# A change to a kernel

A Trainium2 kernel in raw Bass for eight cores. Each change is traced through the code before it is run; then its result is given, and at the end why.

## The inputs

From the reference program:

~~~python
D_MODEL = 1024
BATCH = 1
SEQ = 512
DEPTH = 1
BRANCH_WIDTH = D_MODEL // 2
A_DK = 64
A_DV = 2 * A_DK
A_HEADS = BRANCH_WIDTH // A_DV
A_QK = A_HEADS * 2 * A_DK
B_DK = 64
B_DV = 64
B_HEADS = BRANCH_WIDTH // B_DV
B_GROUPS = 2
B_HPG = B_HEADS // B_GROUPS
CMP_LEN = 32
CMP_STRIDE = 16
SLC_LEN = 64
SLC_TOPK = 16
WIN = 512
PHI_HIDDEN = 256
N_NSA_BRANCH = 3
C_WIDTH = BRANCH_WIDTH
C_WINDOWS = (2, 4, 8, 16)
C_GROUPS = len(C_WINDOWS)
C_GDIM = C_WIDTH // C_GROUPS
N_BRANCH = 3
Q_BLOCK = 128
EPS = 1e-6
NEG_INF = -1e30
BIG = 1e30
SPLIT_SIZES = (A_QK, A_QK, BRANCH_WIDTH, BRANCH_WIDTH,
               B_HEADS * B_DK, N_NSA_BRANCH * 2 * B_GROUPS * B_DK,
               B_HEADS * N_NSA_BRANCH, BRANCH_WIDTH,
               C_WIDTH, C_WIDTH,
               N_BRANCH * D_MODEL)
N_IN = sum(SPLIT_SIZES)
kernel_name = 'hybrid_diff_nsa_pool_block'
_drawn_inputs = setup_inputs
def setup_inputs(seed: int = 0) -> dict:
    key = jax.random.key(seed)
    ks = jax.random.split(key, 20)
    L, D = DEPTH, D_MODEL
    nrm = lambda k, shape, s: jax.random.normal(k, shape, jnp.float32) * s
    return {
        'x': nrm(ks[0], (BATCH, SEQ, D), 1.0),
        'norm_g': 1.0 + nrm(ks[1], (L, D), 0.1),
        'w_in': nrm(ks[2], (L, D, N_IN), D ** -0.5),
        'a_q_g': 1.0 + nrm(ks[3], (L, A_DK), 0.1),
        'a_k_g': 1.0 + nrm(ks[4], (L, A_DK), 0.1),
        'a_lam': nrm(ks[5], (L, 4, A_DK), 0.1),
        'a_subln_g': 1.0 + nrm(ks[6], (L, A_DV), 0.1),
        'b_q_g': 1.0 + nrm(ks[7], (L, B_DK), 0.1),
        'b_k_g': 1.0 + nrm(ks[8], (L, N_NSA_BRANCH, B_DK), 0.1),
        'b_cmp_pos': nrm(ks[9], (L, 2, CMP_LEN, B_DK), 0.1),
        'b_phi_w1': nrm(ks[10], (L, 2, CMP_LEN * B_DK, PHI_HIDDEN), (CMP_LEN * B_DK) ** -0.5),
        'b_phi_w2': nrm(ks[11], (L, 2, PHI_HIDDEN, B_DK), PHI_HIDDEN ** -0.5),
        'c_w': nrm(ks[12], (L, C_GROUPS, C_GDIM, C_GDIM), C_GDIM ** -0.5),
        'c_scale': 1.0 + nrm(ks[13], (L, C_WIDTH), 0.1),
        'w_branch': nrm(ks[14], (L, N_BRANCH, BRANCH_WIDTH, D), BRANCH_WIDTH ** -0.5),
        'w_out': nrm(ks[15], (L, D, D), D ** -0.5),
    }
def setup_inputs(seed=0):
    import zlib
    import numpy as np
    out = dict(_drawn_inputs(seed))
    spreads = {}
    factors = {'a_lam': 17.954, 'b_q_g': 8.0, 'b_k_g': 8.0, 'b_cmp_pos': 6.185, 'a_k_g': 2.889}
    for name, (base, spread) in spreads.items():
        noise = np.random.default_rng([zlib.crc32(name.encode()), seed]).standard_normal(out[name].shape)
        drawn = base * np.exp(spread * noise) if base else spread * noise
        out[name] = __import__('jax').numpy.asarray(drawn.astype(out[name].dtype))
    for name, factor in factors.items():
        out[name] = (out[name] * factor).astype(out[name].dtype)
    return out
~~~

## The kernel

This version passes the check below. Parts that the changes do not touch are left out, as marked.

~~~python
import math
from contextlib import ExitStack
import numpy as np
import concourse.bass as bass
from concourse import mybir
F32, F32R, BF16 = mybir.dt.float32, mybir.dt.float32r, mybir.dt.bfloat16
ALU, ACT, AX = mybir.AluOpType, mybir.ActivationFunctionType, mybir.AxisListType
P = 128
NCORES = 8
EPS, NEG = 1e-6, -1e30
G, HALO = 2, 16
# ... lines 12 to 43 stand in the diff
    AH = BW // (2 * DK)
    BH = BW // DK
    HPG = BH // G
    CP = SEQ // CMP_STRIDE
    NCMP = CP - 1
    CMP_LEN = 2 * CMP_STRIDE
    LP = CMP_LEN // 2
    HID, NH = 256, 2
    NG = 3 * HPG
# ... lines 53 to 59 stand in the diff
    steps = [s if len(s) > 1 else s + (0,) for s in steps]
    def chunk_of(name):
# ... lines 62 to 68 left out
    kv_tiles = [(c, t) for c in KV for t in range(2 if c == "cmp" else NT)]
    LAST = {"sw": 7, "cmp": 3, "ak": 7, "av": 7}
    k_tiles = [("sw", t) for t in range(NT)] + [("ak", t) for t in range(NT)]
# ... lines 72 to 77 left out
    TANHS = [s[1] for s in steps if s[0] == "drain" and s[1] in ("ag", "bg", "cg", "ph")]
    MGS = [s[1] for s in steps if s[0] == "drain" and s[1][:2] == "mg"]
    def drains_dve():
        for s in steps:
            if s[0] == "qn":
# ... lines 83 to 96 stand in the diff
    tr_jobs = [s for s in steps if s[0] in TR_KINDS]
    sc_jobs = [s for s in steps if s[0] in ("sc", "csc")]
# ... lines 99 to 105 left out
    with ctx:
        def sem(name):
            return ctx.enter_context(nc.semaphore(name))
        def sb(name, shape, dt, c=ctx):
            return c.enter_context(nc.sbuf_tensor(name, shape, dt))
        ring = sb("ring", [P, NSLOT, ITEM], F32)
        kv_hi, kv_lo = sb("kv_hi", [P, NUNIT, UNIT], F32R), sb("kv_lo", [P, NUNIT, UNIT], F32R)
        early = ExitStack()
        KB_hi, KB_lo = sb("KB_hi", [P, 2, SEQ], F32R, early), sb("KB_lo", [P, 2, SEQ], F32R, early)
        early.close()
        early = ExitStack()
        late = sb("late_sb", [P, 4 * P + 4 * Q], F32, early)
        pT, oC, oBg = (sb(n, [P, 4, Q], F32, early) for n in ("pT", "oC", "oBg"))
# ... lines 119 to 131 stand in the diff
        oB = sb("oB", [P, HPG, Q], F32)
        ident, identb, ones = sb("ident", [P, P], F32), sb("identb", [P, P], BF16), sb("ones", [P, P], F32)
# ... lines 134 to 146 stand in the diff
        T2 = sb("T2", [P, 2, G, SEQ], F32)
        X = sb("X", [P, LP, 2, G * CP], F32)
        early = ExitStack()
        WT = sb("WT", [P, AH, NT, Q], F32, early)
# ... lines 151 to 160 stand in the diff
        early = ExitStack()
        xr, y_, mT = sb("xr_sb", [P, BW], F32, early), sb("y_", [P, BW], F32, early), sb("mT", [P, NK, Q], F32, early)
        oA = sb("oA", [P, 4, Q], F32, early)
        early.close()
        hT_hi, hT_lo = sb("hT_hi", [P, NK, SEQ], F32R), sb("hT_lo", [P, NK, SEQ], F32R)
# ... lines 166 to 172 stand in the diff
        HTk = T2f[:, o_:o_ + NH * G * CP].rearrange("p (n r) -> p n r", n=NH)
        o_ += NH * G * CP
# ... lines 175 to 178 left out
        kcn = T2f[0:G * CP, o_:o_ + 2 * DK].rearrange("p (a d) -> p a d", a=2)
        o_ += 2 * DK
# ... lines 181 to 186 stand in the diff
        def col(a, n=1):
            return st[:, a:a + n]
# ... lines 189 to 192 left out
        rk = col(74, 32).rearrange("p (a h) -> p a h", a=4)
        PARTS = [(0, 1), (1, 2), (2, 4), (4, 6), (6, 8)]
        def part(k):
            return [i for i, (a, b) in enumerate(PARTS) if a <= k < b][0]
# ... lines 197 to 210 stand in the diff
        th_made, gated, mg_done, u_done, g3_tanh, g3_done, pT_done = (sem(n) for n in (
            "th_made", "gated", "mg_done", "u_done", "g3_tanh", "g3_done", "pT_done"))
        q_normed, lam_s, lam_e, fac_done = sem("q_normed"), sem("lam_s"), sem("lam_e"), sem("fac_done")
        scores, maxed, exped, scaled = sem("scores"), sem("maxed"), sem("exped"), sem("scaled")
        x_pad, x_made = sem("x_pad"), [sem("x_made_dve"), sem("x_made_pool")]
        kc_ss, kc_rs, kc_done, ptc_zero = sem("kc_ss"), sem("kc_rs"), sem("kc_done"), sem("ptc_zero")
        oa_done, merged, out_done = sem("oa_done"), sem("merged"), sem("out_done")
        dve_link, act_link, pool_link = sem("dve_link"), sem("act_link"), sem("pool_link")
# ... lines 219 to 234 left out
        def wait_made(eng, c):
            if c in SMALL:
                eng.wait_ge(small_made, SMALL.index(c) + 1)
            else:
                wait_own(eng, last_item(c))
# ... lines 240 to 262 left out
        def wait_unit_used(eng, u):
            c, k = SPLITS[u]
            if k == LAST[c]:
                eng.wait_ge(kv_made, kv_tiles.index((c, 1 if c == "cmp" else NT - 1)) + 1)
            else:
                eng.wait_ge(used_kv, len([1 for c_, k_ in SPLITS[:u + 1] if k_ != LAST[c_]]))
        def wait_kv_made(eng, c, t):
# ... lines 270 to 286 stand in the diff
        def wait_tr_free(eng, job):
            if tr_jobs.index(job):
                eng.wait_ge(tr_free, tr_jobs.index(job))
        def wait_tr_drained(eng, job):
            eng.wait_ge(tr_free, tr_jobs.index(job) + 1)
        def free_tr(ins):
            ins.then_inc(tr_free, 1)
        def wait_hi(eng, job):
            eng.wait_ge(tr_hi, hi_jobs.index(job) + 1)
# ... lines 296 to 299 left out
        def bc(v, shape):
            while len(v.shape) < len(shape):
                v = v.unsqueeze(len(v.shape))
            return v.broadcast_to(shape)
        def blocks_of(eng, c):
            for g in range(G):
                b = T2[:, c, g, :]
                src = bass.AP(b.tensor, b.offset, [list(b.ap[0]), [2, LP], [CMP_STRIDE, NCMP]])
                ins = eng.tensor_tensor(X[:, :, c, g * CP:g * CP + NCMP], src,
                                        bc(pos[:, c * LP:(c + 1) * LP], [P, LP, NCMP]), ALU.add)
            return ins
# ... lines 311 to 322 stand in the diff
                if n >= NSLOT:
                    was = STREAM[n - NSLOT]
                    c = chunk_of(was)
                    if c in KV:
                        sp.wait_ge(lo_done, unit(c, 4 * int(was.split(".")[1]) + 3) + 1)
                    else:
                        wait_own(sp, was)
                sp.dma_start(ring[:, n % NSLOT, :], wst[n]).then_inc(ring_in[n % NSLOT], 16)
# ... lines 331 to 336 left out
        def _(pool):
# ... lines 338 to 352 left out
            def power(dst, src, scale, add):
                link(pool.tensor_scalar(dst, src, scale, add, ALU.mult, ALU.add))
                return pool.tensor_tensor(dst, dst, half_pow[0:dst.shape[0], :].broadcast_to(list(dst.shape)), ALU.pow)
            for step in steps:
# ... lines 357 to 363 stand in the diff
                    link(pool.tensor_tensor(sqo[:, 0:2, :], sqo[:, 0:2, :], sqo[:, 2:4, :], ALU.add))
                    pool.tensor_tensor(sso[:, :], sqo[:, 0, :], sqo[:, 1, :], ALU.add)
# ... lines 366 to 372 left out
                    pool.sem_inc(ro_done, 1)
                elif kind == "sums":
# ... lines 375 to 384 stand in the diff
                        ins = power(dst, src, 1.0 / DK, e2[:, step[2]:step[2] + 1])
                    elif kind == "qs":
# ... lines 387 to 401 left out
                elif kind == "phi2":
                    pool.wait_ge(kc_ss, 1)
                    power(krs[0:G * CP, :], kss[0:G * CP, :], 1.0 / DK, EPS).then_inc(kc_rs, 1)
# ... lines 405 to 408 left out
                    pool.memset(PTc, 0.0).then_inc(ptc_zero, 1)
                    pool.wait_ge(ptc_zero, 1)
# ... lines 411 to 423 stand in the diff
                kind, a = step[0], step[1]
                if kind == "x":
                    if a == 0:
                        act.wait_ge(c_in, 16)
                    act.wait_ge(x_in[part(a)], 16)
                    act.activation(hT_hi[:, a, :], xall[:, a, :], ACT.Copy, scale=gcol[:, a:a + 1]).then_inc(hT_hi_done, 1)
                elif kind == "split":
                    u = unit(a, step[2])
                    name, raw = raw_of(a, step[2])
                    if a == "sw":
                        act.wait_ge(sw_in[part(step[2])], 16)
                    else:
                        wait_loaded(act, name)
                    if u >= NUNIT:
# ... lines 438 to 444 stand in the diff
                    act.activation(xall[:, 4 * a:4 * a + 4, :], xall[:, 4 * a:4 * a + 4, :], ACT.Square).then_inc(sqx_done, 1)
# ... lines 446 to 448 left out
                elif kind == "rrow":
                    wait_tr_made(act, step)
                    act.activation(rall[:, :], tr_bank, ACT.Copy).then_inc(tr_free, 1)
                    wait_tr_drained(act, step)
                    act.sem_inc(rrow_done, 1)
                elif kind == "kd":
                    t = step[2]
                    wait_kv_made(act, a, t)
# ... lines 457 to 484 stand in the diff
                        act.wait_ge(ss_done, j - 1)
                    act.activation(sqk[:, j % 2, 0:HB], own_bank("pva")[:, 0:HB], ACT.Square).then_inc(sq_done, 1)
                elif kind == "ktd":
# ... lines 488 to 490 left out
                    if a == "ak":
                        act.activation(KA_hi[:, :, t * P:(t + 1) * P], tr_bank.rearrange("p (b s) -> p b s", b=AH), ACT.Copy).then_inc(tr_hi, 1)
# ... lines 493 to 495 left out
                elif kind == "qtd":
# ... lines 497 to 499 left out
                    src = halves(tr_bank)
                    act.activation(four(Q_hi[0:Q, u0:u0 + 4, 0:Q]), src[0:Q], ACT.Copy)
                    act.activation(four(Q_hi[Q:2 * Q, u0:u0 + 4, Q:2 * Q]), src[Q:2 * Q], ACT.Copy).then_inc(tr_hi, 1)
                elif kind == "drain":
                    if a in ("ag", "bg", "cg"):
# ... lines 505 to 511 left out
                        act.activation(th[:, :], own_bank(a)[:, 0:HB], ACT.Tanh, scale=hro).then_inc(th_made, 1)
                    elif a == "ph":
# ... lines 514 to 517 left out
                        act.activation(th[:, :], own_bank(a)[:, 0:HB], ACT.Tanh, scale=0.5).then_inc(th_made, 1)
# ... lines 519 to 526 stand in the diff
                        act.wait_ge(ro_done, 1)
                        act.activation(G3[:, :, :].rearrange("p a j -> p (a j)"), own_bank(a)[:, 0:NG], ACT.Tanh, scale=hro).then_inc(g3_tanh, 1)
                    elif a == "cu":
                        wait_made(act, a)
                        act.activation(U[:, :], own_bank(a)[0:QH, :], ACT.Copy, scale=r80[0:QH, :]).then_inc(u_done, 1)
                    elif a == "pool":
                        wait_made(act, a)
                        act.activation(pT[:, :, :].rearrange("p g t -> p (g t)"), own_bank(a)[:, 0:4 * Q], ACT.Copy).then_inc(pT_done, 1)
# ... lines 535 to 564 left out
                elif kind == "gtr":
                    wait_tr_made(act, step)
                    src = halves(tr_bank)
# ... lines 568 to 580 left out
                elif kind == "htr":
                    wait_tr_made(act, step)
                    src = tr_bank[:, 0:NH * P].rearrange("p (n c r) -> p c n r", n=NH, c=2)
# ... lines 584 to 605 left out
        def _(dve):
# ... lines 607 to 609 left out
            for step in steps:
# ... lines 611 to 619 left out
                elif kind == "ssum":
# ... lines 621 to 624 left out
                    if a == 1:
# ... lines 626 to 632 stand in the diff
                    dve.tensor_copy(fold[0:Q, :], ident[0:Q, 0:Q])
# ... lines 634 to 668 left out
                elif kind in ("ks", "qs"):
                    job = ("k",) + step[1:] if kind == "ks" else step
                    j = sq_jobs.index(job)
                    nh = BH if a == "ak" else 4
                    dve.wait_ge(sq_done, j + 1)
                    if j >= 4:
                        dve.wait_ge(rk_done, j - 3)
                    dve.reduce_sum(ssk[:, j % 4, 0:nh], sqk[:, j % 2, 0:nh * DK].rearrange("p (h d) -> p h d", d=DK), AX.X).then_inc(ss_done, 1)
                elif kind == "kn":
# ... lines 678 to 696 stand in the diff
                    dve.wait_ge(rk_done, j + 1)
# ... lines 698 to 713 left out
                elif kind == "qtd":
                    wait_hi(dve, ("qtr", a))
                    u0 = 0 if a == "aq" else AH
                    src = halves(tr_bank)
# ... lines 718 to 732 left out
                elif kind == "drain":
# ... lines 734 to 738 left out
                    elif a[:2] == "pv":
                        wait_made(dve, a)
                        src = own_bank(a)[:, 0:HB].rearrange("p (a q) -> p a q", a=HPG)
# ... lines 742 to 753 left out
                elif kind == "mx":
                    n = pt_jobs.index(("pt", a))
                    dve.wait_ge(scores, sc_jobs.index(("sc", a)) + 1)
                    dve.tensor_reduce(negmax[:, n % 2:n % 2 + 1], PS[:, B_SC, :], AX.X, ALU.max, negate=True).then_inc(maxed, 1)
                elif kind == "ps":
# ... lines 759 to 763 left out
                    c = scl[:, n % 2:n % 2 + 1]
# ... lines 765 to 778 stand in the diff
                    link(dve.tensor_tensor(zag[:, :], zag[:, :], t, ALU.mult))
                    dve.sem_inc(oa_done, 1)
                elif kind == "cmpd":
                    wait_kv_made(dve, "cmp", a)
# ... lines 783 to 802 left out
                elif kind == "csc":
                    dve.wait_ge(scores, sc_jobs.index(step) + 1)
                    sc = PS[:, B_SC, 0:P].rearrange("p (a b) -> p a b", a=HPG)
# ... lines 806 to 829 left out
                    link(dve.scalar_tensor_tensor(y_[:, h], S[0][:, h], 1.0, half_bank("wb0", a), ALU.add, ALU.mult))
# ... lines 831 to 839 left out
                    dve.tensor_tensor(acc[:, h], half_bank("wo", a), xr[:, h], ALU.add).then_inc(out_done, 1)
        @block.tensor
        def _(pe):
# ... lines 843 to 845 left out
            def own_piece(name):
                c, i = chunk_of(name), int(name.split(".")[1])
                w = ring[:, slot_of(name), :]
                bank = own_bank(c)
# ... lines 850 to 926 left out
            def transposes(step, views):
                wait_tr_free(pe, step)
                for i, v in enumerate(views):
                    n = v.shape[0]
                    ins = pe.transpose(tr_bank[0:v.shape[1], i * n:(i + 1) * n], v, ident[0:n, 0:n])
                ins.then_inc(tr_made, 1)
            def blocks(z, n):
                return [z[:, i * P:(i + 1) * P] for i in range(n)]
            for step in steps:
                kind, a = step[0], step[1]
                if kind == "own":
# ... lines 938 to 944 stand in the diff
                            ins = pe.matmul(bank[rows_(g), 0:NG], ho[:, k, HALO:QH], bbg_w[:, k, g * NG:(g + 1) * NG], start=k == 0, stop=k == NK - 1)
# ... lines 946 to 951 stand in the diff
                    pe.wait_ge(ssum_done, 2)
# ... lines 953 to 960 left out
                elif kind == "kv":
                    k = step[2]
                    u = unit(a, k)
                    pe.wait_ge(lo_done, u + 1)
# ... lines 965 to 971 stand in the diff
                        ins = three(PS[:, t, :], s, m, k == 0, k == NK - 1)
                        if k == NK - 1:
                            ins.then_inc(kv_made, 1)
                    if k != NK - 1:
                        ins.then_inc(used_kv, 1)
                elif kind == "cmp":
                    u = unit("cmp", a)
                    pe.wait_ge(lo_done, u + 1)
                    for k in (2 * a, 2 * a + 1):
                        for c in range(2):
# ... lines 982 to 986 left out
                            if k == NK - 1:
                                ins.then_inc(kv_made, 1)
                    if a != 3:
                        ins.then_inc(used_kv, 1)
                elif kind == "ktr":
# ... lines 992 to 998 stand in the diff
                elif kind == "qtr":
                    pe.wait_ge(q_normed, [s[1] for s in steps if s[0] == "qn"].index(a) + 1)
# ... lines 1001 to 1036 left out
                elif kind == "pv":
                    bank = small_bank(f"pv{a}")
# ... lines 1039 to 1050 left out
                elif kind == "pva":
                    bank = small_bank("pva")
# ... lines 1053 to 1061 left out
                elif kind == "pool":
                    bank = small_bank("pool")
# ... lines 1064 to 1068 left out
                elif kind == "cw":
                    bank = small_bank("cw")
# ... lines 1071 to 1077 left out
                elif kind == "htr":
                    wait_drained(pe, "ph")
                    transposes(step, blocks(zh, 2))
# ... lines 1081 to 1087 stand in the diff
                        for n in range(NH):
                            ins = pe.matmul(tr_bank[:, (1 + g) * DK:(2 + g) * DK], HTv[:, n, g].rearrange("p r b -> p (r b)"), w2[:, 1, n, :],
# ... lines 1090 to 1100 left out
def kernel(x, norm_g, w_in, a_q_g, a_k_g, a_lam, a_subln_g, b_q_g, b_k_g, b_cmp_pos, b_phi_w1, b_phi_w2, c_w, c_scale,
           w_branch, w_out):
    from concourse.bass_utils import run_bass_kernel_spmd
    S, D = x.shape[1:]
    q, bw, dk = S // NCORES, D // 2, 64
    w, at, widths = w_in[0], 0, {}
    for n, size in (("aq", bw), ("ak", bw), ("av", bw), ("ag", bw), ("bq", bw), ("cmp", 4 * dk), ("sw", 8 * dk), ("bbg", 24),
                    ("bg", bw), ("cu", bw), ("cg", bw), ("mg0", D), ("mg1", D), ("mg2", D)):
        widths[n] = w[:, at:at + size]
# ... lines 1110 to 1113 left out
    bank = {n: by_k(widths[n], 8 if n == "cmp" else 4) for n in ("aq", "ak", "av", "ag", "bq", "cmp", "sw", "bg", "cu", "cg")}
    bank.update({f"mg{b}": by_k(widths[f"mg{b}"], 2) for b in range(3)})
    bank["ph"] = b_phi_w1[0].reshape(2, 4, 4, P, 256).transpose(1, 3, 2, 0, 4).reshape(4, P, ITEM)
    bank["wb0"], bank["wb2"] = by_k(w_branch[0, 0], 2), by_k(w_branch[0, 2], 2)
# ... lines 1118 to 1131 stand in the diff
        band = np.zeros((P, 4, q), np.float32)
        for g, n in enumerate(WINDOWS):
# ... lines 1134 to 1148 stand in the diff
    r = run_bass_kernel_spmd(nc, maps, core_ids=list(range(NCORES)))
    return np.concatenate([r.results[c]["out"] for c in range(NCORES)])[None]
~~~

## The check

Each version is built for the chip and then run in the instruction-level simulator with its race detector on. The run must end, and the outputs must be finite and agree with the reference within bounds. A version can fail by a data race, a semaphore race, a deadlock, NaN or inf, wrong values, a read of memory that it has not written, or a refusal by the build. The simulator fills memory that was never written with NaN and refuses most reads of bytes that still belong to an earlier tile.

## Change 1, to the kernel above

~~~diff
--- before.py
+++ after.py
@@ -12,32 +12,32 @@
 CMP_STRIDE = 16
 LAM_INIT = 0.8 - 0.6 * math.exp(-0.3 * 0)
 WINDOWS = (2, 4, 8, 16)
-STREAM = """sw.0 sw.1 bq.0 bq.1 ag.0 ag.1 aq.0 aq.1 cmp.0 bg.0 bg.1 ak.0 ph.0 ph.1 ph.2 ph.3 ak.1 cg.0 cg.1 cu.0 cu.1 av.0
-    mg0.0 mg0.1 mg0.2 mg0.3 mg1.0 mg1.1 av.1 mg1.2 mg1.3 mg2.0 mg2.1 mg2.2 mg2.3 wb2.0 wb2.1 wb1.0 wb1.1 wb0.0 wb0.1
-    wo.0 wo.1 wo.2 wo.3""".split()
+STREAM = """sw.0 sw.1 bq.0 bq.1 ag.0 ag.1 aq.0 aq.1 cmp.0 bg.0 bg.1 cg.0 ak.0 cg.1 mg0.0 mg0.1 mg0.2 ak.1 mg0.3 ph.0 ph.1 ph.2 ph.3
+    mg1.0 av.0 mg1.1 mg1.2 mg1.3 cu.0 av.1 cu.1 mg2.0 mg2.1 mg2.2 mg2.3 wb2.0 wb2.1 wb1.0 wb1.1 wb0.0 wb0.1 wo.0 wo.1 wo.2 wo.3""".split()
 ITEM = 2048
 SCHEDULE = """
-    x 0, split sw 0, x 1, split sw 1, x 2, split sw 2, x 3, split sw 3, kv sw 0, ownh, x 4, x 5, kv sw 1, x 6, x 7,
-    split sw 4, kv sw 2, osum, ssq 0, split sw 5, ssum 0, kv sw 3, own bq.0, ssq 1, split sw 6, consts, kv sw 4, ssum 1,
-    split sw 7, own bq.1, qs bq, kv sw 5, bbg, sums, qn bq, kv sw 6, own ag.0, drain bbg, gates, kv sw 7, own ag.1, drain ag,
-    rdiag, split cmp 0, split cmp 1, kd sw 0, ks sw 0, qtr bq, qtd bq, kd sw 1, ks sw 1, own aq.0, gate ag, kd sw 2, kn sw 0,
-    ks sw 2, kn sw 1, kd sw 3, ks sw 3, own aq.1, rrow, qs aq, ktr sw 0, ktd sw 0, kn sw 2, kn sw 3, cmp 0, split cmp 2, qn aq,
-    ktr sw 1, ktd sw 1, own bg.0, cmp 1, split cmp 3, sc 4, mx 4, qtr aq, qtd aq, own bg.1, cmp 2, split ak 0, ps 4, drain bg,
-    pt 4, sc 5, mx 5, ptd 4, cmp 3, split ak 1, ps 5, gate bg, kv ak 0, split ak 2, cmpd 0, cmpd 1, pt 5, ptd 5, sc 6, mx 6, kv ak 1, split ak 3,
-    xb 0, xb 1, ps 6, gtr bg, pt 6, ptd 6, sc 7, mx 7, kv ak 2, split ak 4, ps 7, own ph.0, kv ak 3, pt 7, ptd 7, split ak 5, sc 8, mx 8, own ph.1, pv 0, kv ak 4,
-    split ak 6, ps 8, drain pv0, pt 8, ptd 8, sc 9, mx 9, own ph.2, kv ak 5, split ak 7, ps 9, pt 9, ptd 9, own ph.3, drain ph, sc 10, mx 10,
-    kv ak 6, split av 0, ps 10, htr, pt 10, ptd 10, sc 11, mx 11, late, own cg.0, kv ak 7, split av 1, ps 11, phi2, kd ak 0, ks ak 0,
-    own cg.1, drain cg, kctr, pt 11, ptd 11, kd ak 1, kn ak 0, ks ak 1, gate cg, own cu.0, kd ak 2, kn ak 1, ks ak 2, pv 1, csc,
-    kd ak 3, kn ak 2, ks ak 3, drain pv1, cps, split av 2, ktr ak 0, ktd ak 0, own cu.1, ktr ak 1, ktd ak 1, kn ak 3, drain cu, cpt, split av 3,
-    kv av 0, gtr cg, pv 2, drain pv2, own mg0.0, split av 4, kv av 1, ktr ak 2, ktd ak 2, pool, drain pool,
-    own mg0.1, split av 5, kv av 2, ktr ak 3, ktd ak 3, own mg0.2, split av 6, kv av 3, sc 0, mx 0, own mg0.3, drain mg0, ps 0, split av 7,
-    kv av 4, pt 0, ptd 0, sc 1, mx 1, cw, drain cw, own mg1.0, ps 1, kv av 5, pt 1, ptd 1, sc 2, mx 2, own mg1.1, own mg1.2, ps 2,
-    kv av 6, pt 2, ptd 2, sc 3, mx 3, own mg1.3, drain mg1, own mg2.0, ps 3, kv av 7, pt 3, ptd 3, kd av 0, kd av 1, kd av 2, kd av 3,
-    own mg2.1, own mg2.2, own mg2.3, drain mg2, own wb2.0, own wb2.1, merge 2, pva, own wb1.0, oa, own wb1.1, merge 1, otr, otd,
+    x 0, split sw 0, x 1, split sw 1, x 2, split sw 2, x 3, split sw 3, kv sw 0, x 4, x 5, split sw 4, kv sw 1, x 6, x 7, split sw 5,
+    kv sw 2, ssq 0, ssum 0, split sw 6, kv sw 3, ssq 1, ssum 1, ownh, split sw 7, kv sw 4, consts, kv sw 5, own bq.0, sums, osum,
+    kv sw 6, own bq.1, qs bq, kv sw 7, bbg, rdiag, qn bq, drain bbg, own ag.0, qtr bq, kd sw 0, ks sw 0, qtd bq, gates, own ag.1,
+    kd sw 1, ks sw 1, kn sw 0, drain ag, split cmp 0, kd sw 2, ks sw 2, kn sw 1, own aq.0, kd sw 3, ks sw 3, gate ag, ktr sw 0, ktd sw 0,
+    kn sw 2, own aq.1, split cmp 1, kn sw 3, qs aq, cmp 0, ktr sw 1, ktd sw 1, qn aq, rrow, split cmp 2, cmp 1, own bg.0, split cmp 3,
+    sc 4, mx 4, cmp 2, split ak 0, own bg.1, drain bg, ps 4, qtr aq, qtd aq, cmp 3, split ak 1, gate bg, own cg.0, pt 4, ptd 4, sc 5, mx 5,
+    cmpd 0, cmpd 1, kv ak 0, split ak 2, ps 5, own cg.1, drain cg, pt 5, ptd 5, sc 6, mx 6, xb 0, xb 1, gate cg, kv ak 1, split ak 3,
+    ps 6, own mg0.0, pt 6, ptd 6, sc 7, mx 7, gtr bg, kv ak 2, split ak 4, ps 7, own mg0.1, own mg0.2, pt 7, ptd 7, sc 8, mx 8,
+    kv ak 3, split ak 5, ps 8, own mg0.3, drain mg0, pv 0, drain pv0, own ph.0, pt 8, ptd 8, sc 9, mx 9, kv ak 4, split ak 6, ps 9,
+    own ph.1, pt 9, ptd 9, sc 10, mx 10, kv ak 5, split ak 7, ps 10, own ph.2, pt 10, ptd 10, sc 11, mx 11, late, kv ak 6, split av 0,
+    ps 11, own ph.3, drain ph, own mg1.0, pt 11, ptd 11, kv ak 7, split av 1, htr, kd ak 0, ks ak 0, own mg1.1, kd ak 1, ks ak 1, phi2,
+    kd ak 2, kn ak 0, ks ak 2, pv 1, drain pv1, kd ak 3, kn ak 1, ks ak 3, kctr, own mg1.2, split av 2, kv av 0, kn ak 2, ktr ak 0, ktd ak 0,
+    csc, split av 3, cps, kn ak 3, kv av 1, ktr ak 1, ktd ak 1, own mg1.3, drain mg1, cpt, split av 4, kv av 2, ktr ak 2, ktd ak 2,
+    own cu.0, pv 2, drain pv2, split av 5, kv av 3, ktr ak 3, ktd ak 3, own cu.1, drain cu, split av 6, kv av 4, sc 0, mx 0, gtr cg, pool,
+    drain pool, split av 7, kv av 5, ps 0, pt 0, ptd 0, sc 1, mx 1, cw, drain cw, own mg2.0, kv av 6, ps 1, pt 1, ptd 1, sc 2, mx 2,
+    own mg2.1, kv av 7, ps 2, pt 2, ptd 2, sc 3, mx 3, kd av 0, kd av 1, kd av 2, kd av 3, own mg2.2, ps 3, own mg2.3, drain mg2, pt 3, ptd 3,
+    own wb2.0, pva, own wb2.1, oas, merge 2, oan, own wb1.0, own wb1.1, otr, otd, merge 1,
     own wb0.0, merge0 0, own wb0.1, mtr 0, merge0 1, own wo.0, own wo.1, mtr 1, own wo.2, final 0, own wo.3, final 1
 """
-def hybrid_trunk(nc, xT, wst, consts_in, xoT, rows_in, bbg_in, w2_in, late_in, xr_in, out):
-    D, SEQ = xT.shape
+NCONST = 8 + 1 + 32 + 4
+def hybrid_trunk(nc, xc, wst, misc_in, late_in, xr_in, out):
+    D, SEQ = xc.shape[1] // 512 * 128, 512
     NT, NK, Q, DK = SEQ // P, D // P, out.shape[0], 64
     QH = Q + HALO
     BW = D // 2
@@ -53,7 +53,7 @@
     HB = BW // 2
     NSLOT, NUNIT = 7, 4
     UNIT = 512
-    xT_k = xT.rearrange("(k p) t -> p k t", p=P)
+    NROWS = 12 * DK
     def parse(text):
         return tuple(int(w) if w.isdigit() else w for w in text.split())
     steps = [parse(t) for t in SCHEDULE.split(",")]
@@ -83,14 +83,14 @@
                 yield s[1]
             elif s[0] == "drain" and s[1] in ("ph", "cw", "pv0", "pv1", "pv2"):
                 yield s[1]
-            elif s[0] == "oa":
+            elif s[0] == "oan":
                 yield "pva"
             elif s[0] == "merge":
                 yield f"wb{s[1]}"
             elif s[0] == "merge0" and s[1] == 1:
                 yield "wb0"
     DVE_DRAINED = list(drains_dve())
-    sq_jobs = [("k",) + s[1:] if s[0] == "ks" else s for s in steps if s[0] in ("ks", "qs", "oa")]
+    sq_jobs = [("k",) + s[1:] if s[0] == "ks" else s for s in steps if s[0] in ("ks", "qs", "oas")]
     assert [j[1:] for j in sq_jobs if j[0] == "k"] == [s[1:] for s in steps if s[0] == "kd" and s[1] != "av"]
     assert [s[1:] for s in steps if s[0] == "kn"] == k_tiles
     TR_KINDS = ("osum", "sums", "rrow", "ktr", "qtr", "pt", "gtr", "otr", "htr", "phi2", "kctr", "cpt", "mtr")
@@ -119,13 +119,16 @@
         acc = sb("acc", [P, BW], F32, early)
         early.close()
         sb("all_of_KB", [P, 4 * SEQ], F32)
+        early = ExitStack()
+        kn = sb("kn", [P, NT * BW], F32, early)
+        early.close()
         vA, vB = sb("vA", [P, NT, BW], F32), sb("vB", [P, NT, 2, P], F32)
         Q_hi, Q_lo = sb("Q_hi", [P, AH + HPG, P], F32R), sb("Q_lo", [P, AH + HPG, P], F32R)
         ho = sb("ho", [P, NK, QH], F32)
         Pr = sb("Pr", [P, 2, SEQ], F32)
-        kn, sqk = sb("kn", [P, 2 * BW], F32), sb("sqk", [P, 2, BW], F32)
+        sqk = sb("sqk", [P, 2, BW], F32)
         rall = sb("rall", [P, SEQ], F32)
-        S_0 = sb("S_0", [P, BW], F32)
+        S = [sb(f"S_{b}", [P, BW], F32) for b in range(3)]
         U = sb("U", [QH, BW], F32)
         zqa, zqb, zag, zbg, zcg, th = (sb(n, [P, HB], F32) for n in ("zqa", "zqb", "zag", "zbg", "zcg", "th"))
         gBT, gCT = (sb(n, [P, 4, Q], F32) for n in ("gBT", "gCT"))
@@ -134,13 +137,12 @@
         fold = sb("fold", [P, Q], F32)
         mask, cmask = sb("mask", [P, SEQ], BF16), sb("cmask", [P, CP], BF16)
         kgain, again, subln = sb("kgain", [P, 3, DK], F32), sb("again", [P, DK], F32), sb("subln", [P, 2 * DK], F32)
-        cin = sb("cin", [P, NK + 1 + 2 * LP + 4], F32)
         G3 = sb("G3", [P, HPG, 3], F32)
         st = sb("st", [P, 112], F32)
         half_pow = sb("half_pow", [P, 1], F32)
         warm = sb("warm", [P, 1], F32)
-        w2 = sb("w2_sb", [P, 2, NH, DK], F32)
         KC_hi, KC_lo = sb("KC_hi", [P, CP], F32R), sb("KC_lo", [P, CP], F32R)
+        cin = sb("cin", [P, NCONST], F32)
         early = ExitStack()
         xall = sb("xall", [P, NK, SEQ], F32, early)
         early.close()
@@ -151,10 +153,9 @@
         early.close()
         PT = sb("PT", [P, NT, HPG, P], F32)
         early = ExitStack()
-        rows = sb("rows_all", [P, rows_in.shape[0]], F32, early)
+        misc = sb("misc_sb", [P, misc_in.shape[1]], F32, early)
         iota_k, iota_c = sb("iota_k", [P, SEQ], F32, early), sb("iota_c", [P, CP], F32, early)
-        xoh, sqo = sb("xoh", [P, NK, QH], F32, early), sb("sqo", [P, NK, QH], F32, early)
-        bbg_w = sb("bbg_w", [P, NK, 2 * NG], F32, early)
+        sqo = sb("sqo", [P, NK, QH], F32, early)
         sso, sso2 = sb("sso", [P, QH], F32, early), sb("sso2", [P, 2 * Q], F32, early)
         early.close()
         KA_hi, KA_lo = sb("KA_hi", [P, AH, SEQ], F32R), sb("KA_lo", [P, AH, SEQ], F32R)
@@ -166,7 +167,6 @@
         PS = ctx.enter_context(nc.psum_tensor("PS", [P, 8, 512], F32))
         B_OWN, B_SC, B_TR = 4, 6, 7
         oT = [oA, oBg, oC]
-        S = [S_0] + [vB[:, :, :, :].rearrange("p t b n -> p (t b n)")[:, b * BW:(b + 1) * BW] for b in range(2)]
         T2f = T2[:, :, :, :].rearrange("p c g s -> p (c g s)")
         zh = T2f[:, 0:HID]
         o_ = HID
@@ -181,6 +181,10 @@
         PTc = T2f[:, o_:o_ + HPG * P].rearrange("p (a q) -> p a q", a=HPG)
         o_ += HPG * P
         Pc = T2f[:, o_:o_ + P]
+        m_ = [0, NK * QH, NK * QH + NK * 2 * NG, NK * QH + NK * 2 * NG + NROWS, misc_in.shape[1]]
+        xoh, bbg_w, rows, w2 = (misc[:, a:b] for a, b in zip(m_, m_[1:]))
+        xoh, bbg_w = xoh.rearrange("p (k t) -> p k t", k=NK), bbg_w.rearrange("p (k n) -> p k n", k=NK)
+        w2 = w2.rearrange("p (c n d) -> p c n d", c=2, n=NH)
         diag = Pr[:, 0, :].rearrange("p (t s) -> p t s", t=NT)
         gcol, qp, pos, cs = cin[:, 0:NK], cin[:, NK:NK + 1], cin[:, NK + 1:NK + 1 + 2 * LP], cin[:, NK + 1 + 2 * LP:]
         cw, band = late[:, 0:4 * P], late[:, 4 * P:4 * P + 4 * Q]
@@ -197,14 +201,14 @@
         x_in = [sem(f"x_in{i}") for i in range(len(PARTS))]
         sw_in = [sem(f"sw_in{i}") for i in range(len(PARTS))]
         ring_in = [sem(f"ring_in{i}") for i in range(NSLOT)]
-        c_in, xo_in, rows_done, bbg_done, w2_done, late_done, xr_done, stored = (sem(n) for n in (
-            "c_in", "xo_in", "rows_done", "bbg_done", "w2_done", "late_done", "xr_done", "stored"))
+        c_in = sem("c_in")
+        misc_done, late_done, xr_done, stored = sem("misc_done"), sem("late_done"), sem("xr_done"), sem("stored")
         pool_consts, pool_first, dve_consts = sem("pool_consts"), sem("pool_first"), sem("dve_consts")
         hT_hi_done, hT_lo_done, hi_done, lo_done, used_kv = (sem(n) for n in ("hT_hi_done", "hT_lo_done", "hi_done", "lo_done", "used_kv"))
         ho_done, sqo_done, sso_done, mo_done, ro_done = (sem(n) for n in ("ho_done", "sqo_done", "sso_done", "mo_done", "ro_done"))
         sqx_done, ssum_done, mt_done, rt_done, diag_done, rrow_done = (sem(n) for n in (
             "sqx_done", "ssum_done", "mt_done", "rt_done", "diag_done", "rrow_done"))
-        kv_made, kn_done, va_done, t2_half, t2_done = (sem(n) for n in ("kv_made", "kn_done", "va_done", "t2_half", "t2_done"))
+        kv_made, k_copied, kn_done, va_done, t2_half, t2_done = (sem(n) for n in ("kv_made", "k_copied", "kn_done", "va_done", "t2_half", "t2_done"))
         sq_done, ss_done, rk_done = sem("sq_done"), sem("ss_done"), sem("rk_done")
         tr_made, tr_hi, tr_free = sem("tr_made"), sem("tr_hi"), sem("tr_free")
         used_own, small_made, dve_drained = sem("used_own"), sem("small_made"), sem("dve_drained")
@@ -270,17 +274,19 @@
             eng.wait_ge(kv_made, kv_tiles.index((c, t)) + 1)
         def wait_kn(eng, c, t):
             eng.wait_ge(kn_done, k_tiles.index((c, t)) + 1)
+        def wait_copied(eng, c, t):
+            eng.wait_ge(k_copied, k_tiles.index((c, t)) + 1)
+        def kn_of(c, t):
+            n = BW if c == "ak" else HB
+            return kn[:, t * n:(t + 1) * n]
         KV_ALL = len(kv_tiles)
         def wait_bank_free(eng, c, t):
-            if c == "cmp":
-                wait_kn(eng, "sw", t)
+            if c == "cmp" or (c == "ak" and t >= 2):
+                wait_copied(eng, "sw", t)
             elif c == "ak":
-                if t < 2:
-                    eng.wait_ge(t2_half, t + 1)
-                else:
-                    wait_kn(eng, "sw", t)
+                eng.wait_ge(t2_half, t + 1)
             elif c == "av":
-                wait_kn(eng, "ak", t)
+                wait_copied(eng, "ak", t)
         tr_bank = PS[:, B_TR, :]
         def wait_tr_made(eng, job):
             eng.wait_ge(tr_made, tr_jobs.index(job) + 1)
@@ -311,12 +317,22 @@
         block = ctx.enter_context(nc.Block())
         @block.sync
         def _(sp):
-            for i, (a, b) in enumerate(PARTS):
-                sp.dma_start(xall[:, a:b, :], xT_k[:, a:b, :]).then_inc(x_in[i], 16)
-            for i, (a, b) in enumerate(PARTS):
-                if i >= 3:
-                    r = slice((a % 4) * UNIT, (a % 4 + b - a) * UNIT)
-                    sp.dma_start(ring[:, 1, r], wst[1, :, r]).then_inc(sw_in[i], 16)
+            def x_part(i):
+                a, b = PARTS[i]
+                sp.dma_start(xall[:, a:b, :].rearrange("p k t -> p (k t)"), xc[:, NCONST + a * SEQ:NCONST + b * SEQ]).then_inc(x_in[i], 16)
+            def sw_part(i):
+                a, b = PARTS[i]
+                r = slice((a % 4) * UNIT, (a % 4 + b - a) * UNIT)
+                sp.dma_start(ring[:, a // 4, r], wst[a // 4, :, r]).then_inc(sw_in[i], 16)
+            x_part(0)
+            x_part(1)
+            x_part(2)
+            sw_part(2)
+            x_part(3)
+            sw_part(3)
+            x_part(4)
+            sw_part(4)
+            sp.dma_start(misc[:, :], misc_in).then_inc(misc_done, 16)
             for n, name in enumerate(STREAM):
                 if n < 2:
                     continue
@@ -357,7 +373,7 @@
                 kind, a = step[0], step[1]
                 if kind == "ownh":
                     pool.wait_ge(c_in, 16)
-                    pool.wait_ge(xo_in, 16)
+                    pool.wait_ge(misc_done, 16)
                     pool.tensor_tensor(ho[:, :, :], xoh[:, :, :], bc(gcol, [P, NK, QH]), ALU.mult).then_inc(ho_done, 1)
                     pool.wait_ge(sqo_done, 1)
                     link(pool.tensor_tensor(sqo[:, 0:4, :], sqo[:, 0:4, :], sqo[:, 4:8, :], ALU.add))
@@ -375,10 +391,10 @@
                     pool.wait_ge(mt_done, 1)
                     pool.tensor_tensor(rt, mt, half_pow[:, :].broadcast_to([P, NT]), ALU.pow).then_inc(rt_done, 1)
                     pool.wait_ge(rt_done, 1)
-                elif kind in ("ks", "qs", "oa"):
+                elif kind in ("ks", "qs", "oas"):
                     j = sq_jobs.index(("k",) + step[1:] if kind == "ks" else step)
                     pool.wait_ge(ss_done, j + 1)
-                    n = {"ks": BH if a == "ak" else 2 * G, "qs": 4, "oa": 2}[kind]
+                    n = {"ks": BH if a == "ak" else 2 * G, "qs": 4, "oas": 2}[kind]
                     src, dst = ssk[:, j % 4, 0:n], rk[:, j % 4, 0:n]
                     if kind == "ks":
                         pool.wait_ge(mt_done, 1)
@@ -411,13 +427,9 @@
         @block.scalar
         def _(act):
             link = linker(act, act_link)
-            act.dma_start(cin[:, :], consts_in).then_inc(c_in, 16)
-            for i, (a, b) in enumerate(PARTS[:3]):
+            act.dma_start(cin[:, :], xc[:, 0:NCONST]).then_inc(c_in, 16)
+            for i, (a, b) in enumerate(PARTS[:2]):
                 act.dma_start(ring[:, 0, a * UNIT:b * UNIT], wst[0, :, a * UNIT:b * UNIT]).then_inc(sw_in[i], 16)
-            act.dma_start(xoh[:, :, :].rearrange("p k t -> p (k t)"), xoT).then_inc(xo_in, 16)
-            act.dma_start(rows[:, :], bass.AP(rows_in.tensor, rows_in.offset, [[0, P], [1, rows_in.shape[0]]])).then_inc(rows_done, 16)
-            act.dma_start(bbg_w[:, :, :].rearrange("p k n -> p (k n)"), bbg_in).then_inc(bbg_done, 16)
-            act.dma_start(w2[:, :, :, :].rearrange("p c n d -> p (c n d)"), w2_in).then_inc(w2_done, 16)
             act.wait_ge(pool_first, 1)
             link(act.activation(warm[:, :], warm[:, :], ACT.Exp))
             for step in steps:
@@ -438,7 +450,7 @@
                         wait_unit_used(act, u - NUNIT)
                     act.activation(kv_hi[:, u % NUNIT, :], raw, ACT.Copy).then_inc(hi_done, 1)
                 elif kind == "ownh":
-                    act.wait_ge(xo_in, 16)
+                    act.wait_ge(misc_done, 16)
                     act.activation(sqo[:, :, :], xoh[:, :, :], ACT.Square).then_inc(sqo_done, 1)
                 elif kind == "ssq":
                     act.wait_ge(hT_lo_done, 4 * a + 4)
@@ -457,28 +469,32 @@
                     bank = PS[:, t, :]
                     act.wait_ge(rt_done, 1)
                     if a == "av":
+                        wait_tr_made(act, ("ktr", "ak", NT - 1))
                         if t == NT - 1:
                             act.dma_start(xr[:, :], xr_in).then_inc(xr_done, 16)
                         act.activation(vA[:, t, :], bank, ACT.Copy, scale=rt[:, t:t + 1]).then_inc(va_done, 1)
                         continue
                     j = sq_jobs.index(("k",) + step[1:])
                     parts = bank.rearrange("p (b v n) -> p b v n", b=2, v=2)
+                    k_ = kn_of(a, t)
                     if a == "sw":
                         act.activation(vB[:, t, :, :], parts[:, :, 1, :], ACT.Copy, scale=rt[:, t:t + 1])
+                        ins = act.activation(k_.rearrange("p (b n) -> p b n", b=2), parts[:, :, 0, :], ACT.Copy)
+                    else:
+                        wait_tr_made(act, ("ktr", "sw", 1))
+                        ins = act.activation(k_, bank, ACT.Copy)
+                    ins.then_inc(k_copied, 1)
+                    wait_copied(act, a, t)
                     if j >= 2:
                         act.wait_ge(ss_done, j - 1)
-                    if a == "ak":
-                        act.activation(sqk[:, j % 2, :], bank, ACT.Square).then_inc(sq_done, 1)
-                    else:
-                        act.activation(sqk[:, j % 2, 0:2 * P].rearrange("p (b n) -> p b n", b=2), parts[:, :, 0, :],
-                                       ACT.Square).then_inc(sq_done, 1)
+                    act.activation(sqk[:, j % 2, 0:k_.shape[1]], k_, ACT.Square).then_inc(sq_done, 1)
                 elif kind == "qs":
                     wait_made(act, a)
                     j = sq_jobs.index(step)
                     if j >= 2:
                         act.wait_ge(ss_done, j - 1)
                     act.activation(sqk[:, j % 2, 0:HB], own_bank(a)[:, 0:HB], ACT.Square).then_inc(sq_done, 1)
-                elif kind == "oa":
+                elif kind == "oas":
                     wait_made(act, "pva")
                     j = sq_jobs.index(step)
                     if j >= 2:
@@ -519,8 +535,6 @@
                     elif a in MGS:
                         b = int(a[2])
                         wait_made(act, a)
-                        if b:
-                            wait_made(act, "pv1")
                         act.activation(S[b][:, :], own_bank(a), ACT.Tanh, scale=hro).then_inc(mg_done, 1)
                     elif a == "bbg":
                         wait_made(act, a)
@@ -626,7 +640,7 @@
                         link(dve.tensor_tensor(rall[:, :], xall[:, 0, :], xall[:, 4, :], ALU.add))
                     dve.sem_inc(ssum_done, 1)
                 elif kind == "consts":
-                    dve.wait_ge(rows_done, 16)
+                    dve.wait_ge(misc_done, 16)
                     dve.wait_ge(c_in, 16)
                     dve.wait_ge(pool_consts, 1)
                     dve.tensor_copy(identb[:, :], ident[:, :])
@@ -678,19 +692,14 @@
                     t = step[2]
                     j = sq_jobs.index(("k",) + step[1:])
                     dve.wait_ge(rk_done, j + 1)
-                    bank = PS[:, t, :]
-                    if a == "ak":
-                        wait_tr_made(dve, ("ktr", "sw", 1) if t < 2 else ("ktr", "ak", t - 2))
-                        dve.tensor_tensor(kn[:, (t % 2) * BW:(t % 2 + 1) * BW].rearrange("p (h d) -> p h d", d=DK),
-                                          bank.rearrange("p (h d) -> p h d", d=DK),
-                                          bc(rk[:, j % 4, :], [P, BH, DK]), ALU.mult).then_inc(kn_done, 1)
-                    else:
-                        v = kn[:, t * 2 * P:(t + 1) * 2 * P].rearrange("p (b g d) -> p b g d", b=2, d=DK)
-                        src = bank.rearrange("p (b v g d) -> p b v g d", b=2, v=2, d=DK)
-                        for b in range(2):
-                            ins = dve.tensor_tensor(v[:, b], src[:, b, 0], bc(rk[:, j % 4, b * G:(b + 1) * G], [P, G, DK]), ALU.mult)
+                    nh = BH if a == "ak" else 4
+                    v = kn_of(a, t).rearrange("p (h d) -> p h d", d=DK)
+                    ins = dve.tensor_tensor(v, v, bc(rk[:, j % 4, 0:nh], [P, nh, DK]), ALU.mult)
+                    if a == "sw":
                         link(ins)
-                        dve.tensor_tensor(v, v, kgain[:, 1:3, :].unsqueeze(2).broadcast_to([P, 2, G, DK]), ALU.mult).then_inc(kn_done, 1)
+                        v = kn_of(a, t).rearrange("p (b g d) -> p b g d", b=2, d=DK)
+                        ins = dve.tensor_tensor(v, v, kgain[:, 1:3, :].unsqueeze(2).broadcast_to([P, 2, G, DK]), ALU.mult)
+                    ins.then_inc(kn_done, 1)
                 elif kind == "qn":
                     j = sq_jobs.index(("qs", a))
                     z = (zqa if a == "aq" else zqb)[:, :].rearrange("p (h d) -> p h d", d=DK)
@@ -765,14 +774,16 @@
                     dve.wait_ge(exped, sc_jobs.index(("sc", a)) + 1)
                     link(dve.reciprocal(c, rowsum[:, n % 2:n % 2 + 1]))
                     dve.tensor_scalar(Pr[:, n % 2, :], Pr[:, n % 2, :], c, f, ALU.mult, ALU.mult).then_inc(scaled, 1)
-                elif kind == "oa":
+                elif kind == "oas":
                     j = sq_jobs.index(step)
                     dve.wait_ge(sq_done, j + 1)
                     dve.wait_ge(rk_done, j - 3)
                     dve.reduce_sum(ssk[:, j % 4, 0:2], sqk[:, j % 2, 0:HB].rearrange("p (h d) -> p h d", h=2), AX.X).then_inc(ss_done, 1)
+                elif kind == "oan":
+                    j = sq_jobs.index(("oas", 0))
                     dve.wait_ge(rk_done, j + 1)
-                    t = kn[:, 0:HB]
-                    wait_tr_made(dve, ("ktr", "ak", NT - 1))
+                    t = y_[:, 0:HB]
+                    dve.wait_ge(kv_made, KV_ALL)
                     link(dve.tensor_tensor(t.rearrange("p (h d) -> p h d", h=2), own_bank("pva")[:, 0:HB].rearrange("p (h d) -> p h d", h=2),
                                            bc(rk[:, j % 4, 0:2], [P, 2, 2 * DK]), ALU.mult))
                     dve.sem_inc(dve_drained, 1)
@@ -938,7 +949,7 @@
                     own_piece(a)
                 elif kind == "bbg":
                     bank = small_bank("bbg")
-                    pe.wait_ge(bbg_done, 16)
+                    pe.wait_ge(misc_done, 16)
                     pe.wait_ge(ho_done, 1)
                     for k in range(NK):
                         for g in range(G):
@@ -946,6 +957,7 @@
                     ins.then_inc(small_made, 1)
                 elif kind == "osum":
                     pe.wait_ge(sso_done, 1)
+                    wait_tr_free(pe, step)
                     pe.matmul(tr_bank[:, 0:2], sso2[:, :], ones[:, 0:2], start=True, stop=True)
                     pe.matmul(tr_bank[0:QH, 2:4], sso[:, :], ones[:, 0:2], start=True, stop=True).then_inc(tr_made, 1)
                 elif kind == "sums":
@@ -965,7 +977,7 @@
                     if a == "sw":
                         pe.wait_ge(hT_lo_done, k + 1)
                     m = (kv_hi[:, u % NUNIT, :], kv_lo[:, u % NUNIT, :])
-                    for t in range(NT):
+                    for t in (2, 3, 0, 1) if a == "ak" and k == 0 else range(NT):
                         if k == 0:
                             wait_bank_free(pe, a, t)
                         s = [h[:, k, t * P:(t + 1) * P] for h in (hT_hi, hT_lo)]
@@ -992,7 +1004,7 @@
                     t = step[2]
                     if a == "ak":
                         wait_kn(pe, "ak", t)
-                        transposes(step, blocks(kn[:, (t % 2) * BW:(t % 2 + 1) * BW], 4))
+                        transposes(step, blocks(kn_of("ak", t), 4))
                     else:
                         wait_kn(pe, "sw", 2 * t + 1)
                         transposes(step, blocks(kn[:, t * BW:(t + 1) * BW], 4))
@@ -1081,7 +1093,7 @@
                 elif kind == "phi2":
                     wait_tr_drained(pe, ("htr", 0))
                     wait_tr_free(pe, step)
-                    pe.wait_ge(w2_done, 16)
+                    pe.wait_ge(misc_done, 16)
                     for n in range(NH):
                         pe.matmul(tr_bank[0:G * CP, 0:DK], HTk[:, n, :], w2[:, 0, n, :], start=n == 0, stop=n == NH - 1)
                     for g in range(G):
@@ -1118,14 +1130,13 @@
     bank["wb1"] = by_k(pairs(w_branch[0, 1].T).T, 2)
     bank["wo"] = w_out[0].reshape(2, 4, P, D).transpose(1, 2, 0, 3).reshape(4, P, ITEM)
     wst = np.stack([bank[n.split(".")[0]][int(n.split(".")[1])] for n in STREAM])
-    xT = np.ascontiguousarray(x[0].T)
+    def columns(v):
+        return v.reshape(D // P, P, -1).transpose(1, 0, 2).reshape(P, -1)
+    xT = x[0].T
     padded = np.concatenate([np.zeros((D, HALO), x.dtype), xT], axis=1)
-    shared = {
-        "xT": xT, "wst": np.ascontiguousarray(wst),
-        "rows": np.concatenate([v.reshape(-1) for v in (a_q_g, a_k_g, b_q_g, b_k_g, a_subln_g, a_lam)]),
-        "bbg": np.ascontiguousarray(widths["bbg"].reshape(D // P, P, 24).transpose(1, 0, 2).reshape(P, -1)),
-        "w2": np.ascontiguousarray(b_phi_w2[0].reshape(2, 2, P, dk).transpose(2, 0, 1, 3).reshape(P, -1)),
-    }
+    rows = np.concatenate([v.reshape(-1) for v in (a_q_g, a_k_g, b_q_g, b_k_g, a_subln_g, a_lam)])
+    w2 = b_phi_w2[0].reshape(2, 2, P, dk).transpose(2, 0, 1, 3).reshape(P, -1)
+    wst = np.ascontiguousarray(wst)
     maps = []
     for c in range(NCORES):
         t = np.arange(c * q, (c + 1) * q)
@@ -1134,15 +1145,16 @@
             for i in range(q):
                 band[HALO + i - n + 1:HALO + i + 1, g, i] = 1.0 / min(t[i] + 1, n)
                 band[HALO + i, g, i] -= 1.0
-        maps.append({**shared,
-                     "consts": np.concatenate([norm_g[0].reshape(D // P, P).T, np.tile(t, 2)[:, None],
-                                               b_cmp_pos[0].reshape(2, -1, P).transpose(2, 0, 1).reshape(P, -1),
-                                               c_scale[0].reshape(-1, P).T], axis=1).astype(np.float32),
-                     "xoT": np.ascontiguousarray(padded[:, c * q:c * q + q + HALO].reshape(D // P, P, -1).transpose(1, 0, 2).reshape(P, -1)),
+        maps.append({"xc": np.concatenate([norm_g[0].reshape(D // P, P).T, np.tile(t, 2)[:, None],
+                                           b_cmp_pos[0].reshape(2, -1, P).transpose(2, 0, 1).reshape(P, -1),
+                                           c_scale[0].reshape(-1, P).T, columns(xT)], axis=1).astype(np.float32),
+                     "wst": wst,
+                     "misc": np.concatenate([columns(padded[:, c * q:c * q + q + HALO]), columns(widths["bbg"]),
+                                             np.broadcast_to(rows, (P, rows.size)), w2], axis=1),
                      "late": np.concatenate([c_w[0].transpose(1, 0, 2).reshape(P, -1), band.reshape(P, -1)], axis=1),
                      "xr": np.ascontiguousarray(x[0, c * q:(c + 1) * q].reshape(q, 2, bw).transpose(1, 0, 2).reshape(P, bw))})
     nc = bass.Bass("TRN2", target_bir_lowering=False)
-    names = ["xT", "wst", "consts", "xoT", "rows", "bbg", "w2", "late", "xr"]
+    names = ["xc", "wst", "misc", "late", "xr"]
     args = [nc.dram_tensor(n, list(maps[0][n].shape), F32, kind="ExternalInput").ap() for n in names]
     args.append(nc.dram_tensor("out", [q, D], F32, kind="ExternalOutput").ap())
     hybrid_trunk(nc, *args)
~~~

### Trace

1. Hunks in order.
 - STREAM and SCHEDULE reordered; `oa` split into `oas`/`oan`; NCONST; xc replaces xT.
 - NROWS; DVE_DRAINED and sq_jobs use the new names.
 - kn grows to 2048 floats over vA's bytes; S_1 and S_2 get their own space; w2 leaves its own tensor; cin moves; misc (xoh, bbg_w, rows, w2) sits in KA's early region.
 - Semaphores misc_done and k_copied.
 - wait_bank_free uses k_copied.
 - SP/ACT load lists change.
 - ownh/consts/bbg/phi2 wait misc_done.
 - kd copies k to SBUF; kn works in place; kd av waits for ktr ak 3.
 - mg drain drops its pv1 wait; oan uses y_.
 - osum gains wait_tr_free; kv ak 0 visits banks 2,3,0,1.
 - Host packing.

2. Host shapes. NCONST = 8+1+32+4 = 45, the four pieces put before `columns(xT)`. xc has 45+4096 = 4141 columns, and `4141 // 512 * 128` = 1024 = D. x_part(4) reads columns 45+3072 to 45+4096. misc: 8·80 = 640, 8·24 = 192, rows 64+64+64+192+128+256 = 768 = 12·64, w2 256, total 1856. m_ = [0,640,832,1600,1856] cuts at the same points.

3. Loads. ACT loads UNITs 0 and 1 of ring slot 0 under sw_in[0] and sw_in[1]. sw_part(2): a//4 = 0, UNITs 2 to 3. sw_part(3) and (4): slot 1, UNITs 0 to 1 and 2 to 3. Each semaphore has one DMA adding 16, so `wait_ge(sw_in[part(..)], 16)` means landed.

4. misc bytes. Is w2 overwritten before phi2 reads it? KA_hi spans 8192 bytes; w2 lies at 6400 to 7424, inside head 3. `ktd ak 0` writes head 3 columns 0:128, bytes 6144 to 6656, which overlap w2. On PE, phi2's matmuls precede `ktr ak 0`, whose last transpose increments tr_made, and the drain follows that transpose. The Trainium skill's TensorE page says matmuls finish in program order. phi2 is therefore done reading. The early group totals 7424+2048+128+2560+320+512 = 12992 bytes, below KA's 16384.

5. Space. S_1 and S_2 add 4096 bytes, kn's old 4096 go, w2's 1024 go: no growth.

6. kn over vA. Both are 8192 bytes. sw tile t takes floats 256t to 256t+256; `ktr sw t` reads 512t to 512t+512, tiles 2t and 2t+1, after `wait_kn(pe, "sw", 2 * t + 1)`. Does an ak copy destroy sw data? `wait_tr_made(act, ("ktr", "sw", 1))` stands before it. Does av destroy ak data? `wait_tr_made(act, ("ktr", "ak", NT - 1))` stands before every vA write.

7. In-place kn. ACT copies with k_copied, waits for it, then Squares k_ into sqk with sq_done. DVE sums after sq_done, Pool gives rk_done, and DVE multiplies in place after `rk_done, j + 1`. The Square's read thus precedes the write. The second sw multiply comes after `link(ins)`. Heads are in (b,g) order in copy, sum and gain.

8. rk slots. sq_jobs: qs bq 0, sw 1 to 4, qs aq 5, ak 6 to 9, oas 10. Pool overwrites slot j%4 after DVE's sum j. Readers of j−4: qn bq before ks sw 3; kn sw 0 before qs aq; kn sw 1, 2, 3 before ks ak 0, 1, 2; qn aq before ks ak 3; kn ak 0 before oas. All stand earlier on DVE. ACT's ss_done waits: kd sw 2 (j=3) needs 2, given by ks sw 0; kd sw 3 needs 3, given by ks sw 1.

9. Banks 0 to 3. Nothing but ACT now reads sw or ak tiles in PSUM, and k_copied comes after both reads of an sw bank on ScalarE's FIFO. cmp takes banks 0 and 1 after sw copies; ak takes 2 and 3 after sw copies, 0 and 1 after t2_half; av after ak copies. Could the order 2,3,0,1 disturb the used_kv increment? It sits on the last issued matmul, and only k=0 is permuted; `start` is per bank at k=0. kd ak 3 stands before kv av 0, so no cycle.

10. Operand units, four slots. split cmp 0 (u=8) needs kv sw 4; split ak 3 (u=15) needs cmp 3; split av 0 (u=20) needs kv ak 4; split av 3 needs kv ak 7; split av 7 needs kv av 3. Each is earlier in the schedule.

11. Ring, seven slots. ak.1 is item 17 and frees for av.0 (24) after split ak 7, which stands before own ph.2; split av 0 comes later. av.0 frees for mg2.0 (31) after split av 3, well before own mg2.0. wb2.1 (36) needs split av 7, also earlier. The own pieces appear in STREAM order. No cycle.

12. Own banks, if assigned by first use (the assignment lines are left out): bq, bbg, ag, aq, bg, cg, mg0, pv0, ph, mg1, pv1, cu, pv2, pool, cw, mg2, wb2, pva, wb1, wb0, wo. Each needs the one two before drained. Tight ones: cu after drain mg1, pv2 after drain pv1, pva after drain mg2, wb1 after merge 2, wb0 after oan, wo after merge 1. All drains come earlier. The SMALL order bbg, pv0, pv1, pv2, pool, cw, pva is that of the old schedule.

13. TR bank. sums now precedes osum, and osum gained `wait_tr_free(pe, step)`; sums at index 0 has nothing to wait for. The drains are left out, but the helpers index tr_jobs from steps.

14. S and the removed pv1 wait. It protected vB, which S[1] and S[2] covered; they now have separate tensors, so nothing remains to protect.

15. oan. y_ lies over hT. Are reads of hT over? `dve.wait_ge(kv_made, KV_ALL)` covers every kv matmul. merge0 overwrites y_ later on DVE after the linked read. DVE_DRAINED lists wb2 then pva, matching merge 2 then oan. The Pool branch that handles a non-ks, non-qs kind is partly unseen; n has an `oas` entry.

16. Startup. consts now precedes sums on DVE and waits misc_done, c_in and pool_consts; misc is issued by SP without any wait. ownh on ACT and Pool waits misc_done alone before sqo_done. rdiag still follows sums, and rrow still precedes mx 4, which reuses Pr's bytes.

17. No fault was found. The riskiest new access is w2 inside KA_hi, closed by phi2 preceding `ktr ak 0` on PE with `ins.then_inc(tr_made, 1)`; next is kn over vA, closed by the ktr ak 3 wait. The residual risk lies in left-out lines under the new order. The forecast is a pass.

Verdict before the run: it passes the check (chance of passing: 80 in 100).

### Result

The version passed the check. It also gave the right result on a Trainium2 chip.

## Why change 1 passed

A near version failed with a data race:

~~~text
PsumBankConflict: PSUM bank conflict (core 0): DVE READ(PS) and the earlier PE WRITE(PS) both use PSUM bank 7, partitions 0-31, and nothing orders them: the earlier instruction is PE instruction #86 and engine DVE is only synchronized with PE instructions through #84.
Prior Instruction I-1143 :  PE Matmult out=[dt.float32@PS_set+3586:[[4096, 80], [1, 2]]] in=[dt.float32@ones_set:[[128, 128], [1, 2]], dt.float32@sso_set:[[80, 128], [1, 80]]] start_tensor_calc=True stop_tensor_calc=True tile_size=(128, 128) tile_position=(0, 0)  update:S[tr_made]++1
[cut]
~~~

From that version to this one:

~~~diff
--- before.py
+++ after.py
@@ -958,4 +958,5 @@
                 elif kind == "osum":
                     pe.wait_ge(sso_done, 1)
+                    wait_tr_free(pe, step)
                     pe.matmul(tr_bank[:, 0:2], sso2[:, :], ones[:, 0:2], start=True, stop=True)
                     pe.matmul(tr_bank[0:QH, 2:4], sso[:, :], ones[:, 0:2], start=True, stop=True).then_inc(tr_made, 1)
~~~

The tightest place is PSUM bank 7. The old schedule ran `osum` before `sums`, so `osum` was the first entry of `tr_jobs` and needed no wait for a free bank. The new schedule runs `sums, osum`, so `osum` is index 1 and its matmuls write the bank that `sums` has just filled. The added `wait_tr_free(pe, step)` makes PE wait for `tr_free` to reach 1, the release after the first job's drain; that drain's lines are left out.

The near version differs only by this line. Its message names the second `osum` matmul, PE #86: output 80 partitions by 2 columns, from `sso` and `ones`, incrementing `tr_made`. It conflicts with a DVE read ordered only through PE #84. Likely #84 is the last `sums` matmul and the read is DVE's drain of `sums`.

The rule comes from the message and the Trainium skill's PSUM page: two engines may not use one bank and quadrant at once, even at different columns. By that page the unguarded version could raise PSUM_COLLISION on a chip (not run).

The trace in hindsight. Step 13 decided it: it found `osum` second in the bank's job order and the wait that was added. Step 17 ranked `w2` and `kn` as the riskiest and did not name this bank. In step 16 one statement is false and one misleads. "ownh on ACT and Pool waits misc_done alone": Pool also has `pool.wait_ge(c_in, 16)`. "consts now precedes sums" holds but is no change, since it already did in the old schedule; what changed is that it now follows `ssum 1` and `split sw 7` and precedes `osum`. Steps 12, 13, 15 and 17 rested partly on left-out lines: bank assignment, the drains and a Pool branch. The pass settles those doubts for the simulator, and the chip gave the right result in its run.

To carry over. When a schedule edit moves a job that writes a shared PSUM bank out of first place, check that it waits for the previous job's reader to release the bank, even where it needed no wait before.
